# A change to a kernel

A Trainium2 kernel in raw Bass. Each change is traced through the code before it is run; then its result is given, and at the end why.

## The inputs

From the reference program:

~~~python
D_MODEL = 1024
BATCH = 1
SEQ = 512
DEPTH = 2
N_A_LAYERS = DEPTH // 2
N_B_LAYERS = DEPTH - N_A_LAYERS
D_FF = 2816
RMS_EPS = 1e-6
RWKV_HEAD = 64
RWKV_HEADS = D_MODEL // RWKV_HEAD
DECAY_LORA = 64
AAA_LORA = 64
GATE_LORA = 128
GN_EPS = 64e-5
ATT_HEAD = 64
Q_HEADS = D_MODEL // ATT_HEAD
KV_HEADS = 4
GROUP = Q_HEADS // KV_HEADS
WINDOW = 128
BLOCK = 128
KV_WIDTH = KV_HEADS * ATT_HEAD
MASK_VALUE = -1e30
DEPTH_2 = 1
SB_HEADS = 8
SB_HEAD_DIM = 64
SB_WIDTH = SB_HEADS * SB_HEAD_DIM
MLA_HEADS = 8
MLA_NOPE_DIM = 64
MLA_ROPE_DIM = 32
MLA_V_DIM = 64
MLA_Q_RANK = 384
MLA_KV_RANK = 256
MLA_WIDTH = MLA_HEADS * MLA_V_DIM
MLA_QK_DIM = MLA_NOPE_DIM + MLA_ROPE_DIM
Q_BLOCK = 128
ROPE_BASE = 10000.0
EPS = 1e-6
SPLITS = (SB_WIDTH, SB_WIDTH, SB_WIDTH, SB_WIDTH,
          MLA_Q_RANK, MLA_KV_RANK, MLA_ROPE_DIM, MLA_WIDTH,
          D_MODEL, D_MODEL)
IN_WIDTH = int(sum(SPLITS))
SPLIT_POINTS = tuple(int(v) for v in np.cumsum(SPLITS)[:-1])
def setup_inputs(seed=0):
    out = dict(first_inputs(seed))
    for name, value in second_inputs(seed + 1).items():
        if name != "x":
            out[name + "_2"] = value
    return out
def setup_inputs(seed=0):
    import zlib
    import numpy as np
    out = dict(_drawn_inputs(seed))
    spreads = {}
    factors = {'rwkv_w1': 8.0,
     'rwkv_w2': 8.0,
     'attn_b_q': 5.999,
     'attn_sinks': 3.903,
     'b_ada_2': 8.0,
     'norm_gain_2': 8.0,
     'q_norm_gain_2': 8.0,
     'w_uq_2': 8.0,
     'kv_norm_gain_2': 8.0,
     'w_ukv_2': 4.923,
     'w_branch_b_2': 4.798,
     'final_norm_gain_2': 2.786}
    for name, (base, spread) in spreads.items():
        noise = np.random.default_rng([zlib.crc32(name.encode()), seed]).standard_normal(out[name].shape)
        drawn = base * np.exp(spread * noise) if base else spread * noise
        out[name] = __import__('jax').numpy.asarray(drawn.astype(out[name].dtype))
    for name, factor in factors.items():
        out[name] = (out[name] * factor).astype(out[name].dtype)
    return out
~~~

## The kernel

This version passes the check below. Parts that the changes do not touch are left out, as marked.

~~~python
from contextlib import ExitStack
import numpy as np
import concourse.bass as bass
from concourse import mybir
ALU = mybir.AluOpType
ACT = mybir.ActivationFunctionType
F32 = mybir.dt.float32
F32R = mybir.dt.float32r
P = 128
T = 512
D = 1024
KT = D // P
FF = 2816
FT = FF // P
UC = 512
RS = 4
RW = 4
TT = T // P
# ... lines 19 to 21 left out
HEADS = D // 64
KV = 256
# ... lines 24 to 30 left out
FB = FF * 2 // UC
SETB, SETA = 1, 0
# ... lines 33 to 35 left out
def ffn_units(w_in, w_out):
    half = UC // 2
    gate, up = w_in[:, :FF].reshape(D, FB, half), w_in[:, FF:].reshape(D, FB, half)
# ... lines 39 to 90 left out
def program(nc, xT, weights, vectors, masks_in, gather_in, spread_in, rows_in, window_in, ada_in, pos_in, rope_in, fold_in,
            tri_in, mask_a_in, mask_b_in, out):
    n_units = weights.shape[0]
    with ExitStack() as ctx:
# ... lines 95 to 108 left out
        bank = [[ctx.enter_context(nc.psum_tensor(f"bank{s}{m}", [P, T], F32)) for m in range(4)] for s in range(2)]
        h = sb("h", [P, KT, T])
        w_raw = sb("w_raw", [P, RS, UC])
        w_hi = sb("w_hi", [P, RW, UC], F32R)
        w_lo = sb("w_lo", [P, RW, UC], F32R)
# ... lines 114 to 117 left out
        sq = sb("sq", [P, 2, T])
        acc = sb("acc", [P, T])
# ... lines 120 to 122 left out
        rstd = sb("rstd", [P, T])
        x_hi = sb("x_hi", [P, KT, T], F32R)
        x_lo = sb("x_lo", [P, KT, T], F32R)
# ... lines 126 to 132 left out
        gather = sb("gather", [P, KT, 32])
# ... lines 134 to 142 left out
        w_lo_ready = sem("w_lo_ready")
        w_used = sem("w_used")
# ... lines 145 to 171 left out
        def tile_products(pe, outs, ms, hi, lo, first, last, n, i=None, per=0, tell=None):
            pe.wait_ge(w_lo_ready, count(n + 1, i, per))
            s = n % RW
            for m in ms:
                c = slice(m * P, (m + 1) * P)
                pe.matmul(outs[m], w_hi[:, s, c], hi, start=first, stop=False)
                pe.matmul(outs[m], w_hi[:, s, c], lo, start=False, stop=False)
                done = pe.matmul(outs[m], w_lo[:, s, c], hi, start=False, stop=last)
                if tell is not None and m < ms[-1]:
                    done.then_inc(tell, 1)
            return done
        def unit_products(pe, outs, hi, lo, first, last, n, i=None, per=0, tell=None):
            tile_products(pe, outs, range(len(outs)), hi, lo, first, last, n, i, per, tell).then_inc(w_used, 1)
# ... lines 185 to 196 left out
        def vcol(name, k):
            return vec[:, VEC.at[name] + k:VEC.at[name] + k + 1]
# ... lines 199 to 204 left out
            def tell(self, *label):
                self.told = self.told % len(self.at) + 1
                assert self.at[label] == self.told, (label, self.told)
                return self.sem, 1
        sq_last = sb("sq_last", [P, T], at=where["diag"])
# ... lines 210 to 252 left out
        def sums_of(pe, out, src, first, last):
            for t in range(TT):
                done = pe.matmul(out[:, t * 64:(t + 1) * 64], src[:, t * P:(t + 1) * P], ones[:, 0:64], start=first and t == 0, stop=last and t == TT - 1,
                                 skip_group_check=True)
# ... lines 257 to 278 left out
        def norm_wide(pe, nm, out):
            pe.wait_ge(rinv_ready, nm.index + 1)
            for t in range(TT):
                done = pe.matmul(out[:, t * P:(t + 1) * P], rinv[:, t:t + 1].to_broadcast([P, P]), ident[:], start=True, stop=True)
            done.then_inc(wide_ready, 1)
# ... lines 284 to 303 left out
        acc_ff, acc_hf, tmp_hf = (sb(n, [P, T], at=where["x_lo"] + (4 + j) * 4 * T) for j, n in enumerate(("acc_ff", "acc_hf", "tmp_hf")))
        base, ms, root2, inv2 = (sb(n, [P, TT]) for n in ("base", "ms", "root2", "inv2"))
# ... lines 306 to 415 left out
                dve.scalar_tensor_tensor(out=ms[:], in0=ms[:], scalar=1.0 / D, in1=base[:], op0=ALU.mult, op1=ALU.add).then_inc(*iv.tell("ms"))
# ... lines 417 to 419 left out
        x_hi_ready = sem("x_hi_ready")
        x_lo_ready = sem("x_lo_ready")
        rstd_ready = sem("rstd_ready")
# ... lines 423 to 448 left out
        def ffn_tensor(pe, s):
            odd = 1 - s.even
            def block(b, set_, n, i=None, k0=0):
                for k in range(k0, KT):
# ... lines 453 to 460 left out
                    if b == 0:
                        pe.wait_ge(x_lo_ready, s.x0 + k + 1)
# ... lines 463 to 488 left out
        def input_parts_scalar(act, s, updates):
            for k in range(KT):
# ... lines 491 to 495 left out
                act.activation(x_hi[:, k, :], h[:, k, :], ACT.Copy, scale=vcol(gain, k)).then_inc(x_hi_ready, 1)
                square(act, s.pre, k, h[:, k, :])
            if s.kv is not None:
                for k in range(KT):
                    act.wait_ge(w_used, s.kv + k + 1)
                    act.activation(x_hi[:, k, :], h[:, k, :], ACT.Copy, scale=vcol(s.gain_in, k)).then_inc(x_hi_ready, 1)
        def input_low(dve, s, k, gain, x0):
            dve.wait_ge(x_hi_ready, x0 + k + 1)
            dve.scalar_tensor_tensor(out=x_lo[:, k, :], in0=h[:, k, :], scalar=vcol(gain, k),
                                     in1=x_hi[:, k, :].bitcast(F32), op0=ALU.mult, op1=ALU.subtract).then_inc(x_lo_ready, 1)
# ... lines 506 to 523 left out
        def ffn_scalar(act, s):
            norm_root(act, s.pre, bank[s.pre_at][0], D)
            act.wait_ge(wide_ready, s.pre.index + 1)
            act.activation(rstd[:], bank[s.pre_at][1][:], ACT.Copy).then_inc(rstd_ready, 1)
            def block(b, i=None):
# ... lines 529 to 531 left out
                for p in range(2):
# ... lines 533 to 535 left out
                    act.activation(o, u_buf[:, p, :], ACT.Copy).then_inc(mid_hi_ready, 1)
# ... lines 537 to 541 left out
        def ffn_vector(dve, s):
# ... lines 543 to 547 left out
            def block(b, set_, i=None):
                dve.wait_ge(w_used, count(s.u0 + (b + 1) * KT, i, 2 * KT))
                dve.wait_ge(rstd_ready, s.rs + 1)
                for p in range(2):
                    dve.tensor_tensor(g_buf[:, p, :], bank[set_][p][:], rstd[:], ALU.mult).then_inc(bank_read, 1)
                for p in range(2):
                    if b:
                        dve.wait_ge(mid_lo_ready, count(s.mid0 + 2 * b + p - 1, i, 4))
                    dve.tensor_tensor(u_buf[:, p, :], bank[set_][2 + p][:], rstd[:], ALU.mult).then_inc(bank_read, 1)
# ... lines 557 to 588 left out
        u_arr = sb("u_arr", [P, KT, T + 1], at=where["s_arr"] + 4 * KT * T)
        tg_hi = sb("tg_hi", [P, T], F32R, at=where["u_arr"] + 16448)
        tg_lo = sb("tg_lo", [P, T], F32R, at=where["tg_hi"] + 4 * T)
        assert where["tg_lo"] + 4 * T <= where["mid_hi"] + 2 * 4 * FT * T
        a_arr = sb("a_arr", [P, KT, T], at=where["f"])
        wa_hi = sb("wa_hi", [P, T], F32R)
        wa_lo = sb("wa_lo", [P, T], F32R)
        reset = sb("reset", [P, T])
        omu = sb("omu", [P, 7 * KT])
        head_a = sb("head_a", [P, T])
        head_b = sb("head_b", [P, T], at=where["rstd"])
# ... lines 600 to 606 left out
        t_cum = sb("t_cum", [P, T], at=where["tg_lo"] + 4 * T)
        t_mid = sb("t_mid", [P, T], at=where["tg_lo"] + 8 * T)
        t_em = sb("t_em", [P, T], at=where["wa_hi"])
        t_kk = sb("t_kk", [P, T], at=where["acc"])
        t_gate = sb("t_gate", [P, T], at=where["diag"])
        rk = [sb(f"rk_{home}", [P, T], at=where[home]) for home in ("acc", "reset", "diag", "rstd")]
        r_gather = sb("r_gather", [P, KT, HEADS])
        segments = sb("segments", [P, KT, 8])
        start = sb("start", [P, 2, CHUNKS])
        def chunks(t):
            return t.rearrange("p (c t) -> p c t", t=CH)
# ... lines 618 to 623 stand in the diff
            return v_arr[:, k if k < 4 else k % 2, T:] if k < 6 else grown[k - 6][:]
        at_ = [where["x_hi"]]
        def pair_buffer(name, shape):
            t = sb(name, shape, at=at_[0])
            at_[0] += 4 * int(np.prod(shape[1:]))
            assert at_[0] <= where["x_hi"] + 2 * 4 * KT * T
            return t
        def core_buffer(name, shape, home, shift=0):
            return sb(name, shape, at=where[home] + shift)
        invs = [core_buffer(f"inv{p}", [P, 2, 8, CH], "u_arr", 4096 * p) for p in range(2)]
        solved, mixed_a, turned = (core_buffer(n, [P, 2, 8, P], "x_hi", a) for a, n in ((4096, "solved"), (16384, "mixed_a"), (24576, "turned")))
        mab = core_buffer("mab", [P, 2, 8, CH], "x_hi", 12288)
        z_mat, e_mat = (core_buffer(n, [P, 2, 8, CH], home) for n, home in (("z_mat", "sq"), ("e_mat", "wa_hi")))
        state = core_buffer("state", [P, 2, 8, CH], "u_arr", 8192)
        keys_own = core_buffer("keys_own", [P, 3, 16 * CH], "diag")
        k_tok, mrk, mak = (keys_own[:, w, :].rearrange("p (u n t) -> p u n t", u=2, t=CH) for w in range(3))
        beside = core_buffer("beside", [P, 2, (where["tg_lo"] + 4 * T - where["u_arr"] - 12288) // 4], "u_arr", 12288)
        b_tok, mrb = (beside[:, w, 0:16 * CH].rearrange("p (u n t) -> p u n t", u=2, t=CH) for w in range(2))
        assert where["tg_lo"] + 4 * T + 4096 <= where["masks"] and where["wa_lo"] == where["wa_hi"] + 4 * T
        assert where["rstd"] == where["diag"] + 4 * T and where["x_hi"] == where["diag"] + 4096
        class Rwkv:
            def __init__(self, first_unit, x_tiles, updates):
                self.x0, self.h0 = x_tiles, KT * updates
                self.n_lora = first_unit
                self.n_k = first_unit + KT
                self.n_lora2 = self.n_k + 2 * KT
                self.n_r = self.n_lora2 + 4
                self.n_v = self.n_r + 2 * KT
                self.n_g = self.n_v + 2 * KT
                self.u1 = self.n_g + 2
                self.rows = KT
                self.end = self.u1 + 2 * KT
                self.pre, self.post, self.post_at = Norm(KT, ODD), Norm(KT, (6, 7), late=True), SETA
                self.rs, self.inner = new_rstd(), False
                self.gain_in, self.gain_out, self.bias, self.half = "norm02", "norm03", None, 1.0
        u_ready = sem("u_ready")
        mix_ready = sem("mix_ready")
# ... lines 661 to 676 stand in the diff
            return (s.n_k, s.n_r)[q // KT - 1] + KT + q % KT + 1
        all_banks = bank[SETA] + bank[SETB]
        R_BANKS = ([0, 1, 2, 3], [4, 5, 6, 0])
        V_BANKS = ([1, 2, 3, 4], [5, 6, 3, 4])
        WIDE = all_banks[7]
        WIDE_AT = {1: 0, 3: 1, 6: 2, 11: 3, 17: 4, 23: 5, 26: 6, 29: 7}
        def rwkv_tensor(pe, s):
            sa, sb_ = bank[SETA], bank[SETB]
            for k in each:
                n = s.n_lora + k
                pe.wait_ge(w_lo_ready, n + 1)
                pe.wait_ge(*ra("u_hi", k))
                for m in range(4):
                    c, t = slice(m * P, (m + 1) * P), slice(1 - m // 2, T + 1 - m // 2)
                    pe.matmul(sb_[m][:], w_hi[:, n % RW, c], u_hi[:, k, t], start=k == 0, stop=False)
                    pe.matmul(sb_[m][:], w_lo[:, n % RW, c], u_hi[:, k, t], start=False, stop=False)
                if k == KT - 1:
                    sum_square(pe, s.pre, k, sa[0])
                    norm_sums(pe, s.pre, sa[0])
                pe.wait_ge(*rv("u_lo", k))
                for m in range(4):
                    c, t = slice(m * P, (m + 1) * P), slice(1 - m // 2, T + 1 - m // 2)
                    done = pe.matmul(sb_[m][:], w_hi[:, n % RW, c], u_lo[:, k, t], start=False, stop=k == KT - 1)
# ... lines 700 to 724 stand in the diff
                if k == 0:
                    pe.wait_ge(*ra("a", 7))
                pe.matmul(WIDE[:], spread[g, k, :], head_b[g, :], start=True, stop=True).then_inc(*rp.tell("wide", k))
            units = 0
            for b, free, late in ((0, ra("a", 3), None), (1, ra("a", 7), ra("r", 0))):
                outs = [all_banks[n] for n in R_BANKS[b]]
                pe.wait_ge(*free)
                for k in each:
                    n = s.n_r + b * KT + k
                    if b == 0:
                        pe.wait_ge(x_lo_ready, s.x0 + KT + k + 1)
                    pe.wait_ge(w_lo_ready, n + 1)
                    for m, o in enumerate(outs):
                        if late and m == 3 and k == 0:
                            pe.wait_ge(*late)
                        c = slice(m * P, (m + 1) * P)
                        pe.matmul(o[:], w_hi[:, n % RW, c], x_hi[:, k, :], start=k == 0, stop=False)
                        pe.matmul(o[:], w_hi[:, n % RW, c], x_lo[:, k, :], start=False, stop=False)
                        done = pe.matmul(o[:], w_lo[:, n % RW, c], x_hi[:, k, :], start=False, stop=k == KT - 1)
                    done.then_inc(w_used, 1)
# ... lines 745 to 747 left out
            for b, free, late in ((0, ra("r", 3), ra("r", 4)), (1, ra("r", 7), None)):
                outs = [all_banks[n] for n in V_BANKS[b]]
                pe.wait_ge(*free)
                for k in each:
                    n = s.n_v + b * KT + k
                    if b == 0:
                        pe.wait_ge(x_lo_ready, s.x0 + 2 * KT + k + 1)
                    pe.wait_ge(w_lo_ready, n + 1)
                    for t, o in enumerate(outs):
                        if k == 0 and b == 0 and t == 3:
                            pe.wait_ge(*late)
                        if k == 0 and b == 1 and t >= 2:
                            pe.wait_ge(*ra("v", 0, t))
                        c = slice(t * P, (t + 1) * P)
                        pe.matmul(o[:], x_hi[:, k, c], w_hi[:, n % RW, :], start=k == 0, stop=False)
                        pe.matmul(o[:], x_lo[:, k, c], w_hi[:, n % RW, :], start=False, stop=False)
                        done = pe.matmul(o[:], x_hi[:, k, c], w_lo[:, n % RW, :], start=False, stop=k == KT - 1)
                    done.then_inc(w_used, 1)
# ... lines 766 to 768 left out
        def rwkv_scalar(act, s):
            act.wait_ge(*rv("zero"))
            act.activation(u_hi[:, :, 0:1], u_arr[:, :, 0:1], ACT.Copy).then_inc(*ra.tell("zero_hi"))
            for k in each:
                act.wait_ge(h_ready, s.h0 - KT + k + 1)
                act.activation(u_hi[:, k, 1:T + 1], h[:, k, :], ACT.Copy, scale=vcol(s.gain_in, k)).then_inc(*ra.tell("u_hi", k))
                square(act, s.pre, k, h[:, k, :])
            norm_root(act, s.pre, bank[SETA][0], D)
# ... lines 777 to 797 stand in the diff
            act.activation(tg_raw, tg_raw, ACT.Sigmoid).then_inc(*ra.tell("g_in"))
            act.wait_ge(*ra("g_in"))
            act.activation(wa_hi[:], wa_raw, ACT.Copy).then_inc(*ra.tell("wa_hi"))
            act.activation(tg_hi[:], tg_raw, ACT.Copy).then_inc(*ra.tell("tg_hi"))
            def norm_square(k):
                act.wait_ge(*ra("k", k))
                act.activation(square_of(k), k_arr[:, k, :], ACT.Square, scale=vcol("k_k", k)).then_inc(*ra.tell("sq", k))
            act.wait_ge(w_used, s.n_k + KT)
            for m in range(4):
                act.activation(k_arr[:, m, :], bank[SETA][m][:], ACT.Copy).then_inc(*ra.tell("k", m))
# ... lines 808 to 818 stand in the diff
                if j == 2:
                    act.wait_ge(*rp("sums"))
                    act.activation(head_a[:], bank[SETA][0][:], ACT.Sqrt).then_inc(*ra.tell("norm"))
                act.wait_ge(w_used, s.n_lora2 + j + 1)
                arr, name, bias = ((s_arr, "sg", "w0"), (a_arr, "a", "a0"))[j // 2]
# ... lines 824 to 834 stand in the diff
                if k >= 4:
                    act.wait_ge(*rv("R", k - 4 if k < 6 else k - 2))
                act.activation(grown_of(k), t_mid[:], ACT.Exp, scale=-KAPPA).then_inc(*ra.tell("Ep", k))
                act.activation(t_em[:], t_mid[:], ACT.Exp, scale=KAPPA).then_inc(*ra.tell("Em", k))
                act.activation(start[:, k % 2, :], middle(t_cum), ACT.Exp, scale=KAPPA).then_inc(*ra.tell("E0", k))
                act.wait_ge(*rv("fl", k))
                act.activation(fac[:, k, 0:CHUNKS - 1], fac_log[:, k, 0:CHUNKS - 1], ACT.Exp, scale=-KAPPA).then_inc(*ra.tell("fac", k))
            def r_out(b):
                act.wait_ge(w_used, s.n_r + (b + 1) * KT)
                for m in range(4):
                    act.activation(r_arr[:, 4 * b + m, :], all_banks[R_BANKS[b][m]][:], ACT.Copy).then_inc(*ra.tell("r", 4 * b + m))
            def v_out(b):
# ... lines 847 to 853 stand in the diff
            factors(2)
            r_out(0)
            for q in range(16, 19):
                tile(q)
            factors(3)
            r_out(1)
# ... lines 860 to 867 stand in the diff
        def rwkv_vector(dve, s):
            update_f(dve, f0, 0)
            dve.memset(u_arr[:, :, 0:1], 0.0).then_inc(*rv.tell("zero"))
            dve.wait_ge(*rv("zero"))
            dve.tensor_copy(u_lo[:, :, 0:1], u_arr[:, :, 0:1]).then_inc(*rv.tell("zero_lo"))
            for k in each:
                update_h(dve, f0, k)
                if k + 1 < KT:
                    update_f(dve, f0, k + 1)
                dve.wait_ge(*ra("u_hi", k))
                dve.scalar_tensor_tensor(out=u_lo[:, k, 1:T + 1], in0=h[:, k, :], scalar=vcol(s.gain_in, k), in1=u_hi[:, k, 1:T + 1].bitcast(F32),
                                         op0=ALU.mult, op1=ALU.subtract).then_inc(*rv.tell("u_lo", k))
                add_square(dve, s.pre, k)
            norm_inverse(dve, s.pre)
            dve.memset(reset[:], 1.0).then_inc(*rv.tell("reset"))
            dve.wait_ge(*rv("reset"))
            dve.memset(reset[:].rearrange("p (c t) -> p c t", t=CH)[:, :, 0:1], 0.0).then_inc(*rv.tell("reset0"))
            dve.memset(gn_eps[:], 64e-5).then_inc(*rv.tell("gn_eps"))
            dve.memset(block[:], 0.0).then_inc(*rv.tell("block", 0))
            dve.wait_ge(*rv("block", 0))
            for j in range(2):
                r = slice(64 * j, 64 * j + 64)
                dve.memset(block[r, r], 1.0 / 64).then_inc(*rv.tell("block", 1 + j))
# ... lines 891 to 899 stand in the diff
                if name == "now":
                    dve.tensor_tensor(o, bank[SETB][j][:], rstd[:], ALU.mult).then_inc(*rv.tell(name, j))
                elif name == "back":
                    dve.tensor_tensor(shifted[:, 1:T], bank[SETB][2 + j][:, 1:T], rstd[:, 0:T - 1], ALU.mult).then_inc(*rv.tell(name, j))
                else:
                    dve.wait_ge(*rv("back", j))
                    dve.tensor_tensor(o[:, 1:T], o[:, 1:T], shifted[:, 1:T], ALU.add).then_inc(*rv.tell(name, j))
            def mixing(q):
# ... lines 908 to 931 stand in the diff
            for q in range(KT, 2 * KT):
                tile(q)
            def prepare(k):
                dve.wait_ge(*ra("sg", k))
                if k:
                    dve.wait_ge(*ra("E0", k - 1))
                dve.tensor_tensor_scan(t_cum[:], reset[:], s_arr[:, k, :], 0.0, ALU.mult, ALU.add).then_inc(*rv.tell("cum", k))
                dve.wait_ge(*rv("cum", k))
# ... lines 940 to 943 left out
                if k == 0:
                    dve.wait_ge(*ra("norm"))
# ... lines 946 to 948 left out
                dve.wait_ge(*rp("wide", k))
# ... lines 950 to 953 left out
                dve.wait_ge(*ra("gate", k))
# ... lines 955 to 957 left out
                dve.wait_ge(*ra("E0", k))
# ... lines 959 to 966 left out
            def queries(k):
                dve.wait_ge(*ra("r", k))
                dve.wait_ge(*ra("Ep", k))
# ... lines 970 to 985 left out
        QUADS = KT // 2
# ... lines 987 to 1048 left out
        def core_tensor(pe, s):
# ... lines 1050 to 1076 left out
            for st in STAGES:
                name, m = st[0:2]
                if name == "bonus":
                    pe.wait_ge(*rg("gather", m))
                    pe.wait_ge(*cv("rk", m))
                    pe.matmul(z_bank[0][0:HEADS, :], r_gather[:, m, :], rk[RK_AT[m]][:], start=m == 0, stop=m == KT - 1).then_inc(*cp.tell(*st))
                elif name == "first":
# ... lines 1084 to 1095 left out
                    else:
                        pe.wait_ge(*ra("v", 1, TT - 1))
# ... lines 1098 to 1147 left out
                elif name == "gq":
# ... lines 1149 to 1151 left out
                    tokens((one, other)[u], u, [(lambda p, j, q: solved[half(p), u, slot(j, q), CH:], beside)]).then_inc(*cp.tell(*st))
                elif name == "go":
                    u = st[2]
                    pe.wait_ge(*cv("gq", m, u, 3))
                    tokens((one, other)[u], u, [(lambda p, j, q: values(m, u, p, j, q), keys_own),
                                                (lambda p, j, q: solved[half(p), u, slot(j, q), 0:CH], beside)]).then_inc(*cp.tell(*st))
# ... lines 1158 to 1252 left out
                elif name == "g_var":
                    sums = other[0] if m < QUADS - 2 else group_banks(m, x_bank, one)[0]
# ... lines 1255 to 1277 left out
                elif name == "out":
# ... lines 1279 to 1281 left out
                    pe.wait_ge(x_lo_ready, s.x0 + len(X_ORDER) + m + 1)
# ... lines 1283 to 1288 left out
        rg = Steps("rwkv_pool", [("omu", 0), ("omu", 1)] + [("segment", j) for j in range(8)] + [("fold", k) for k in each] + [("gather", k) for k in each])
        def lora_pool(pool, s):
# ... lines 1291 to 1293 left out
            pool.tensor_scalar(omu[:, 0:6 * KT], vec[:, mu0:mu0 + 6 * KT], -1.0, 1.0, ALU.mult, ALU.add).then_inc(*rg.tell("omu", 0))
            pool.tensor_scalar(omu[:, 6 * KT:], vec[:, ka:ka + KT], -1.0, 1.0, ALU.mult, ALU.add).then_inc(*rg.tell("omu", 1))
            pool.wait_ge(*rg("omu", 1))
            for j, i in enumerate(SEGMENTS):
                source = omu[:, i * KT:(i + 1) * KT] if j < 4 else vec[:, VEC.at[f"mu{i}"]:VEC.at[f"mu{i}"] + KT]
                pool.tensor_copy(segments[:, :, j:j + 1], source.unsqueeze(2)).then_inc(*rg.tell("segment", j))
            for k in each:
                def fold(pool, raw):
                    if raw is None:
                        pool.wait_ge(*rg("fold", k))
                        return
                    if k == 0:
                        pool.wait_ge(*rg("segment", 7))
                    columns = raw.rearrange("p (g c) -> p g c", c=64)
# ... lines 1308 to 1315 stand in the diff
            for u in two:
                if m:
                    pool.wait_ge(*cp("x", m - 1, 5, u))
                for p in two:
                    pool.tensor_copy(invs[p][:, u], masks[:, EYE:EYE + 1, :].to_broadcast([P, 8, CH])).then_inc(*cg.tell("blank", m, u, p))
        def core_pool(pool, s):
            for m in range(QUADS):
                if m:
                    blank(pool, m)
                else:
                    pool.wait_ge(w_used, s.n_v + 2 * KT)
# ... lines 1327 to 1345 left out
            for k in GATED[0]:
                pool.wait_ge(x_hi_ready, s.x0 + len(X_ORDER) + k + 1)
                pool.tensor_tensor(x_lo[:, k, :], a_arr[:, k, :], x_hi[:, k, :].bitcast(F32), ALU.subtract).then_inc(x_lo_ready, 1)
        def core_scalar(act, s):
            z_bank, x_bank, one, other = bank[SETA][0:2], bank[SETA][2:4], bank[SETB][0:2], bank[SETB][2:4]
            for st in STAGES:
                name, m = st[0:2]
                if st == ("bonus", KT - 1):
                    act.wait_ge(*cp(*st))
                    act.activation(head_a[0:HEADS, :], z_bank[0][0:HEADS, :], ACT.Copy).then_inc(*ca.tell(*st, 0))
                if name in ON_ACT:
                    act.wait_ge(*cp(*st))
                if name == "first":
# ... lines 1359 to 1361 left out
                    for j in two:
                        if j:
                            act.wait_ge(*cv(*st, 1))
                        act.activation(mab[half(p), :, 4 * j:4 * j + 4, :], by_tile((z_bank if p else x_bank)[j][half(1 - p), :]), ACT.Copy).then_inc(*ca.tell(*st, j))
                elif name == "solve":
                    for u in two:
                        act.activation(flat(solved[:, u, 0:4, :]), (one, other)[u][0][:], ACT.Copy).then_inc(*ca.tell(*st, u))
                elif name == "x":
# ... lines 1370 to 1372 left out
                    for p in two:
                        if l < 5:
                            act.activation(invs[p][:, u], eight(x_bank[1 - p][:]), ACT.Copy).then_inc(*ca.tell(*st, p))
                        else:
                            act.activation(turned[half(1 - p), u, :, half(p)], eight(x_bank[1 - p][half(1 - p), :]), ACT.Copy).then_inc(*ca.tell(*st, p))
                elif name == "go":
                    u = st[2]
                    for n, (w, p) in enumerate((w, p) for w in two for p in two):
                        act.activation(pair_chunks((k_arr, a_arr)[w], 2 * m + u, p), part((one, other)[u][p], w), ACT.Copy).then_inc(*ca.tell(*st, n))
                elif name in ("a_tok", "b_tok", "k_tok"):
                    for u in two:
                        o = {"a_tok": mixed_a[:, u, :, CH:], "b_tok": b_tok[:, u], "k_tok": k_tok[:, u]}[name].rearrange("p (j q) t -> p q j t", j=2)
                        source = (one if name == "b_tok" else other)[u]
                        act.activation(o, source[:].rearrange("p (q j t) -> p q j t", j=2, t=CH), ACT.Copy).then_inc(*ca.tell(*st, u))
                elif name == "link":
                    c = st[2]
                    for u in two:
                        act.activation(state[half(0), u, c + 1, :], z_bank[0][half(0), chunk(u)], ACT.Copy,
                                       scale=fac[half(0), 2 * m + u, c:c + 1]).then_inc(*ca.tell(*st, u))
                elif name == "g_vt":
                    for u in two:
                        act.activation(bonus_home(m, u), (x_bank if m == QUADS - 1 else other)[u][:], ACT.Copy).then_inc(*ca.tell(*st, u))
# ... lines 1395 to 1398 left out
                elif name == "g_var":
                    sums = other[0] if m < QUADS - 2 else group_banks(m, x_bank, one)[0]
                    act.activation(s_arr[0:HEADS, 2 * m, :], sums[0:HEADS, :], ACT.Sqrt, bias=gn_eps[0:HEADS, :], scale=1.0 / 64).then_inc(*ca.tell(*st, 0))
                elif name == "gated":
                    for i, k in enumerate(GATED[m]):
                        act.wait_ge(*cv("gated", m, i))
                        act.activation(x_hi[:, k, :], a_arr[:, k, :], ACT.Copy).then_inc(x_hi_ready, 1)
        def core_vector(dve, s):
            z_bank, x_bank, one, other = bank[SETA][0:2], bank[SETA][2:4], bank[SETB][0:2], bank[SETB][2:4]
            dve.wait_ge(*ra("v", 1, TT - 1))
            for st in STAGES:
# ... lines 1410 to 1474 left out
                elif name == "g_rec":
                    dve.wait_ge(*ca("g_var", m, 0))
                    dve.reciprocal(s_arr[0:HEADS, 2 * m + 1, :], s_arr[0:HEADS, 2 * m, :]).then_inc(*cv.tell(*st, 0))
# ... lines 1478 to 1488 left out
                elif name == "gated":
                    dve.wait_ge(w_used, s.n_g + 1 + min(m, 1))
                    for i, k in enumerate(GATED[m]):
                        dve.wait_ge(*cv("g_rstd", k // 2, 2 + k % 2))
                        dve.tensor_tensor(a_arr[:, k, :], a_arr[:, k, :], bank[SETB][k % 4][:], ALU.mult).then_inc(*cv.tell(*st, i))
                elif name == "low" and m:
                    if m == 1:
                        dve.wait_ge(x_lo_ready, s.x0 + len(X_ORDER) + len(GATED[0]))
# ... lines 1497 to 1590 left out
        def swa_tensor(pe, s):
            sa, sb_ = bank[SETA], bank[SETB]
# ... lines 1593 to 1643 left out
            for i in ITERATIONS:
# ... lines 1645 to 1653 left out
                for b, k in output[i - STEPS:i - STEPS + 1] if STEPS <= i < STEPS + 4 else output[4:] if i == STEPS + 4 else ():
                    set_ = (SETA, SETB)[b]
# ... lines 1656 to 1716 left out
        def swa_vector(dve, s):
            sa, sb_ = bank[SETA], bank[SETB]
# ... lines 1719 to 1732 left out
            def low(r):
                dve.wait_ge(x_hi_ready, s.x0 + KT + r + 1)
                dve.tensor_tensor(x_lo[:, r, :], sb_[2 + r % 2][:], x_hi[:, r, :].bitcast(F32), ALU.subtract).then_inc(x_lo_ready, 1)
# ... lines 1736 to 1740 left out
            for i in ITERATIONS:
                for a in step_at(i, 0):
# ... lines 1743 to 1747 left out
                    for j in two:
                        for t in two:
                            done = dve.tensor_tensor_reduce(out=score[a % 4][:, j, t, :], in0=sa[2 * x + j][:, t * 2 * P:(t + 1) * 2 * P], in1=window[:, 2 * x + t, :],
                                                            scale=0.125, scalar=rows[:, KV + 2 * r + j:KV + 2 * r + j + 1], op0=ALU.add, op1=ALU.max,
# ... lines 1752 to 1878 left out
        def second_tensor(pe, s):
            sa, sb_ = bank[SETA], bank[SETB]
# ... lines 1881 to 1923 left out
        def second_vector(dve, s):
# ... lines 1925 to 1938 left out
            def step(name, before, out_, *a):
# ... lines 1940 to 1965 left out
        def stick_tensor(pe, s):
            sa, sb_ = bank[SETA], bank[SETB]
# ... lines 1968 to 1973 left out
            def beside(n):
                b, k = n // KT, n % KT
                if b and k == 0:
                    pe.wait_ge(*pa(BESIDE[b - 1][0], 3))
                unit_products(pe, [o[:] for o in sa], x_hi[:, k, :], x_lo[:, k, :], k == 0, k == KT - 1, s.n_in + len(PROJ) * KT + n)
# ... lines 1979 to 2061 left out
        def latent_tensor(pe, s):
            sa, sb_ = bank[SETA], bank[SETB]
# ... lines 2064 to 2116 left out
        def latent_vector(dve, s):
            sa, sb_ = bank[SETA], bank[SETB]
            def low(name, nm, src, hi, lo, tiles):
                for k in range(tiles):
                    dve.wait_ge(*la(f"c{name}_hi", k))
                    dve.scalar_tensor_tensor(out=lo[:, k, :], in0=src[:, k, :], scalar=vcol(f"{name}_norm2", k), in1=hi[:, k, :].bitcast(F32),
                                             op0=ALU.mult, op1=ALU.subtract).then_inc(*lv.tell(f"c{name}_lo", k))
                    add_square(dve, nm, k)
# ... lines 2125 to 2194 left out
        def mla_vector(dve, s):
            s_bank, t_bank, o_bank = bank[SETB][0:3], bank[SETA][0:3], bank[SETB][3]
            dve.wait_ge(mask_loaded, 16)
            dve.wait_ge(w_used, s.n_a)
# ... lines 2199 to 2247 left out
        def branch_tensor(pe, s):
            sa, sb_ = bank[SETA], bank[SETB]
# ... lines 2250 to 2255 left out
            for b, set_ in enumerate((sa, sb_)):
                pe.wait_ge(*bv_("a", 4 * b + 3))
                for k in range(4):
                    pe.wait_ge(x_lo_ready, s.x0 + KT + k + 1)
                    unit_products(pe, [o[:] for o in set_], x_hi[:, 4 + k, :], x_lo[:, k, :], k == 0, k == 3, s.n_b + 4 * b + k)
            for b, set_ in enumerate((sa, sb_)):
                pe.wait_ge(*bv_("sum", 4 * b + 3))
                for k in each:
                    if b == 0:
                        pe.wait_ge(x_lo_ready, s.x0 + KT + 4 + k + 1)
# ... lines 2266 to 2271 left out
        def branch_scalar(act, s):
            act.wait_ge(*mv("o", 7))
            for k in range(4):
                act.activation(x_hi[:, 4 + k, :], mla_z[:, k, :], ACT.Copy).then_inc(x_hi_ready, 1)
            for k in each:
                if k == 4:
                    act.wait_ge(w_used, s.n_out)
                act.wait_ge(*bv_("sum", k))
                act.activation(x_hi[:, k, :], gate_a[:, k, :], ACT.Copy).then_inc(x_hi_ready, 1)
# ... lines 2281 to 2284 left out
        def branch_vector(dve, s):
            sets = (bank[SETA], bank[SETB])
            for k in range(4):
                dve.wait_ge(x_hi_ready, s.x0 + KT + k + 1)
                dve.tensor_tensor(x_lo[:, k, :], mla_z[:, k, :], x_hi[:, 4 + k, :].bitcast(F32), ALU.subtract).then_inc(x_lo_ready, 1)
            for k in each:
                dve.wait_ge(w_used, s.n_a + 4 * (k // 4 + 1))
                dve.tensor_tensor(gate_a[:, k, :], sets[k // 4][k % 4][:], gate_a[:, k, :], ALU.mult).then_inc(*bv_.tell("a", k))
            for b in two:
                for k in range(4 * b, 4 * b + 4):
                    dve.wait_ge(w_used, s.n_b + 4 * (b + 1))
# ... lines 2296 to 2298 left out
                for k in range(4 * b, 4 * b + 4):
                    dve.wait_ge(x_hi_ready, s.x0 + KT + 4 + k + 1)
                    dve.tensor_tensor(x_lo[:, (k + 4) % KT, :], gate_a[:, k, :], x_hi[:, k, :].bitcast(F32), ALU.subtract).then_inc(x_lo_ready, 1)
            for k in each:
                dve.wait_ge(w_used, s.n_out + KT * (k // 4 + 1))
# ... lines 2304 to 2314 left out
        mix = Rwkv(f0.end, KT, 1)
# ... lines 2316 to 2323 left out
        def _(sp):
# ... lines 2325 to 2330 left out
            with sp.Fori(1, n_units // RS) as i:
                for j in range(RS):
                    sp.wait_ge(w_lo_ready, i * RS + (j - RS + 1))
                    load_unit(sp, j, i)
            for n in range(n_units // RS * RS, n_units):
                sp.wait_ge(w_lo_ready, n - RS + 1)
# ... lines 2337 to 2342 left out
        def _(pool):
# ... lines 2344 to 2349 left out
            for n in range(RW):
                split_unit(pool, n)
            core_at = mix.n_g + RW
            assert core_at % RW == 0 and mix.n_lora % RW == 0
            with pool.Fori(0, mix.n_lora // RW - 1) as i:
                for j in range(RW):
                    split_unit(pool, RW + j, i)
            lora_pool(pool, mix)
            ahead = (mix.n_v + KT - mix.n_k) // RW + 1
            with pool.Fori(0, ahead) as i:
# ... lines 2360 to 2365 stand in the diff
            core_pool(pool, mix)
            def split_units(first, end):
                rounds = (end - first) // RW
                with pool.Fori(0, rounds) as i:
                    for j in range(RW):
                        split_unit(pool, first + j, i)
                for n in range(first + rounds * RW, end):
                    split_unit(pool, n)
            swa_at, mla_at = swa.u1 + RW, second.n_a + RW
# ... lines 2375 to 2477 left out
def host(i):
# ... lines 2479 to 2494 left out
    gather, spread = heads_tables()
# ... lines 2496 to 2510 left out
~~~

## The check

Each version is built for the chip and then run in the instruction-level simulator with its race detector on. The run must end, and the outputs must be finite and agree with the reference within bounds. A version can fail by a data race, a semaphore race, a deadlock, NaN or inf, wrong values, a read of memory that it has not written, or a refusal by the build. The simulator fills memory that was never written with NaN and refuses most reads of bytes that still belong to an earlier tile. The race detector takes semaphore waits and drains, with what follows from them, as order. Queue order serves between TensorE's matmuls and transposes, except in the row-tile case below; on another engine it does not order a compute instruction's write after an earlier compute instruction's read, whatever the distance. It also counts as data races, when nothing orders them, two engines on one PSUM bank and 32-partition quadrant, reads included; two matmuls from different row tiles of one tiling mode into one bank and quadrant; and two Pool instructions in which different Q7 cores both read or both write the same 16 partitions, the cores being counted from each operand's start partition. A wait on an engine's compute instruction covers its earlier compute instructions. Most reads of SBUF or PSUM bytes last written under another tensor's name are refused, padding included.

## Change 1, to the kernel above

~~~diff
--- before.py
+++ after.py
@@ -618,6 +618,8 @@
         def middle(t):
             return chunks(t[:])[:, :, CH // 2 - 1:CH // 2]
         grown = [sb(f"grown{j}", [P, T], at=where["u_arr"] + 12288 + 4 * T * j) for j in range(2)]
+        def mix_at(q):
+            return sq[:, q % 2, :] if q % 4 < 2 or q >= KT else (acc, sq_last)[q % 2][:]
         def square_of(k):
             return v_arr[:, k, 0:T] if k < 4 else v_arr[:, k - 4, T:]
         def grown_of(k):
@@ -661,16 +663,18 @@
         mixed = sem("mixed")
         each = range(KT)
         quad = [range(4), range(4, 8)]
+        V_OUT = (2, 3, 0, 1), range(TT)
         FACTORS = ("gate", "Ep", "Em", "E0", "fac")
         rp = Steps("rwkv_pe", ["sums"] + [("wide", k) for k in each])
         ra = Steps("rwkv_act", ["zero_hi"] + [("u_hi", k) for k in each] + ["w_in", "g_in", "wa_hi", "tg_hi"] +
                    [(n, m) for n in ("k", "sq") for m in range(4)] + [(n, m) for n in ("k", "sq") for m in range(4, KT)] + [("sg", m) for m in each] + ["norm"] + [("a", m) for m in each] +
                    [(n, k) for k in range(3) for n in FACTORS] + [("r", m) for m in range(4)] + [(n, 3) for n in FACTORS] +
-                   [("r", m) for m in range(4, KT)] + [(n, k) for k in (4, 5) for n in FACTORS] + [("v", 0, t) for t in range(TT)] +
+                   [("r", m) for m in range(4, KT)] + [(n, 4) for n in FACTORS] + [("gate", 5)] + [("v", 0, t) for t in V_OUT[0]] + [(n, 5) for n in FACTORS[1:]] +
                    [(n, k) for k in (6, 7) for n in FACTORS] + [("v", 1, t) for t in range(TT)])
         PREP = "cum cm fl kk k2 b K B A0 A".split()
+        LORA_IN = [("now", 0), ("back", 0), ("now", 1), ("back", 1), ("in", 0), ("in", 1)]
         rv = Steps("rwkv_dve", ["zero", "zero_lo"] + [("u_lo", k) for k in each] + ["reset", "reset0", "gn_eps"] + [("block", n) for n in range(3)] +
-                   [(n, j) for j in range(2) for n in ("now", "back", "in")] + ["wa_lo", "tg_lo"] +
+                   LORA_IN + ["wa_lo", "tg_lo"] +
                    [(n, 0) for n in PREP[:3]] + ["max", "rec"] + [(n, 0) for n in PREP[3:]] + [(n, k) for k in (1, 2) for n in PREP] + [("R", k) for k in range(3)] + [(n, k) for k in range(3, KT) for n in PREP + ["R"]])
         X_ORDER = [(i, k) for i in (2, 0, 3) for k in each]
         def x_free(s, q):
@@ -700,25 +704,46 @@
                 done.then_inc(w_used, 1)
                 if k < KT - 1:
                     sum_square(pe, s.pre, k, sa[0])
-            norm_wide(pe, s.pre, sa[1])
-            pe.wait_ge(rstd_ready, s.rs + 1)
-            for b, set_ in enumerate((SETA, SETB)):
-                if b:
-                    pe.wait_ge(*rv("back", 1))
-                for k in each:
-                    if b == 0:
-                        pe.wait_ge(x_lo_ready, s.x0 + k + 1)
-                    unit_products(pe, [o[:] for o in bank[set_]], x_hi[:, k, :], x_lo[:, k, :], k == 0, k == KT - 1, s.n_k + b * KT + k)
+            norm_wide(pe, s.pre, sa[3])
+            def keys_early(k):
+                n = s.n_k + k
+                pe.wait_ge(w_lo_ready, n + 1)
+                pe.wait_ge(x_hi_ready, s.x0 + k + 1)
+                for m in range(4):
+                    if k == 0 and m == 3:
+                        pe.wait_ge(rstd_ready, s.rs + 1)
+                    c = slice(m * P, (m + 1) * P)
+                    pe.matmul(sa[m][:], w_hi[:, n % RW, c], x_hi[:, k, :], start=k == 0, stop=False)
+                    pe.matmul(sa[m][:], w_lo[:, n % RW, c], x_hi[:, k, :], start=False, stop=False)
+                pe.wait_ge(x_lo_ready, s.x0 + k + 1)
+                for m in range(4):
+                    done = pe.matmul(sa[m][:], w_hi[:, n % RW, m * P:(m + 1) * P], x_lo[:, k, :], start=False, stop=k == KT - 1)
+                done.then_inc(w_used, 1)
+            for k in each:
+                keys_early(k)
+            pe.wait_ge(*rv("back", 1))
+            for k in each:
+                unit_products(pe, [o[:] for o in sb_], x_hi[:, k, :], x_lo[:, k, :], k == 0, k == KT - 1, s.n_k + KT + k)
+            def low_rank(j, ms):
+                return tile_products(pe, [o[:] for o in (sa, sb_)[j % 2]], ms, wa_hi[:], wa_lo[:], True, True, s.n_lora2 + j)
             pe.wait_ge(*rv("wa_lo"))
-            for j, free in enumerate((ra("k", 3), ra("k", 7), ra("norm"), ra("sg", 7))):
-                if j == 2:
-                    pe.wait_ge(*ra("sg", 0))
-                    for k in each:
-                        g = slice(32 * (k % 4), 32 * (k % 4) + 32)
-                        done = pe.matmul(sa[0][g, :], gather[:, k, :], square_of(k), start=k < 4, stop=k >= 4, skip_group_check=True)
-                    done.then_inc(*rp.tell("sums"))
-                pe.wait_ge(*free)
-                unit_products(pe, [o[:] for o in bank[(SETA, SETB)[j % 2]]], wa_hi[:], wa_lo[:], True, True, s.n_lora2 + j)
+            pe.wait_ge(*ra("k", 3))
+            low_rank(0, range(4)).then_inc(w_used, 1)
+            pe.wait_ge(*ra("k", 7))
+            low_rank(1, range(4)).then_inc(w_used, 1)
+            pe.wait_ge(*ra("sg", 0))
+            for k in each:
+                g = slice(32 * (k % 4), 32 * (k % 4) + 32)
+                done = pe.matmul(sa[0][g, :], gather[:, k, :], square_of(k), start=k < 4, stop=k >= 4, skip_group_check=True)
+            done.then_inc(*rp.tell("sums"))
+            pe.wait_ge(*ra("sg", 3))
+            low_rank(2, (1, 2, 3))
+            pe.wait_ge(*ra("sg", 6))
+            low_rank(3, (0, 1, 2))
+            pe.wait_ge(*ra("norm"))
+            low_rank(2, (0,)).then_inc(w_used, 1)
+            pe.wait_ge(*ra("sg", 7))
+            low_rank(3, (3,)).then_inc(w_used, 1)
             def wide(k):
                 pe.wait_ge(*(rv("kk", k - 1) if k else rv("rec")))
                 g = slice(32 * (k % 4), 32 * (k % 4) + 32)
@@ -777,21 +802,28 @@
             def mix(q):
                 i, k = X_ORDER[q]
                 act.wait_ge(u_ready, k + 1)
-                if q >= 2:
+                if q >= KT + 2:
                     act.wait_ge(x_lo_ready, s.x0 + q - 1)
-                act.activation(sq[:, q % 2, :], u_arr[:, k, 0:T], ACT.Copy, scale=vcol(f"mu{i}", k)).then_inc(mix_ready, 1)
+                elif q >= 4:
+                    act.wait_ge(x_lo_ready, s.x0 + min(q, KT) - 3 + 2 * (q >= KT))
+                act.activation(mix_at(q), u_arr[:, k, 0:T], ACT.Copy, scale=vcol(f"mu{i}", k)).then_inc(mix_ready, 1)
+            def high(q):
+                act.wait_ge(mixed, q + 1)
+                if q >= KT:
+                    act.wait_ge(w_used, x_free(s, q))
+                act.activation(x_hi[:, q % KT, :], mix_at(q), ACT.Copy).then_inc(x_hi_ready, 1)
             def tile(q):
                 if q + 1 < len(X_ORDER):
                     mix(q + 1)
-                act.wait_ge(mixed, q + 1)
-                if q >= KT:
-                    act.wait_ge(w_used, x_free(s, q))
-                act.activation(x_hi[:, q % KT, :], sq[:, q % 2, :], ACT.Copy).then_inc(x_hi_ready, 1)
+                high(q)
             mix(0)
-            act.wait_ge(u_ready, 1)
-            act.activation(rstd[:], bank[SETA][1][:], ACT.Copy).then_inc(rstd_ready, 1)
-            for q in each:
-                tile(q)
+            act.wait_ge(u_ready, 2)
+            act.activation(rstd[:], bank[SETA][3][:], ACT.Copy).then_inc(rstd_ready, 1)
+            high(0)
+            mix(1)
+            for q in range(1, KT):
+                mix(q + 1)
+                high(q)
             act.wait_ge(*rv("in", 0))
             act.activation(wa_raw[0:64, :], wa_raw[0:64, :], ACT.Tanh).then_inc(*ra.tell("w_in"))
             act.wait_ge(*rv("in", 1))
@@ -808,11 +840,13 @@
             act.wait_ge(*rv("tg_lo"))
             for m in range(4):
                 norm_square(m)
-            for q in range(KT, 2 * KT):
+            for q in range(KT, 2 * KT - 2):
                 tile(q)
             act.wait_ge(w_used, s.n_k + 2 * KT)
             for m in range(4):
                 act.activation(k_arr[:, 4 + m, :], bank[SETB][m][:], ACT.Copy).then_inc(*ra.tell("k", 4 + m))
+            for q in range(2 * KT - 2, 2 * KT):
+                tile(q)
             for m in range(4):
                 norm_square(4 + m)
             for j in range(4):
@@ -824,11 +858,13 @@
                 for m in range(4):
                     k = 4 * (j % 2) + m
                     act.activation(arr[:, k, :], bank[(SETA, SETB)[j % 2]][m][:], ACT.Sigmoid, bias=vcol(bias, k)).then_inc(*ra.tell(name, k))
-            def factors(k):
+            def factors(k, beside=None):
                 act.wait_ge(*ra("a", k))
                 if k:
                     act.wait_ge(*rv("k2", k - 1))
                 act.activation(t_gate[:], a_arr[:, k, :], ACT.Identity, scale=vcol("k_a", k), bias=omu[:, 6 * KT + k:6 * KT + k + 1]).then_inc(*ra.tell("gate", k))
+                if beside:
+                    beside()
                 act.wait_ge(*rv("cm", k))
                 if k:
                     act.wait_ge(*rv("A", k - 1))
@@ -847,7 +883,7 @@
                 act.wait_ge(w_used, s.n_v + (b + 1) * KT)
                 if b:
                     act.wait_ge(*rv("R", 5))
-                for t in range(TT):
+                for t in V_OUT[b]:
                     act.activation(v_arr[:, t, b * T:(b + 1) * T], all_banks[V_BANKS[b][t]][:], ACT.Copy).then_inc(*ra.tell("v", b, t))
             factors(0)
             factors(1)
@@ -860,8 +896,7 @@
             for q in range(19, 24):
                 tile(q)
             factors(4)
-            factors(5)
-            v_out(0)
+            factors(5, lambda: v_out(0))
             factors(6)
             factors(7)
             v_out(1)
@@ -891,9 +926,9 @@
             dve.wait_ge(wide_ready, s.pre.index + 1)
             def u_tile(k):
                 dve.scalar_tensor_tensor(out=u_arr[:, k, 1:T + 1], in0=h[:, k, :], scalar=vcol(s.gain_in, k),
-                                         in1=rstd[:] if k else bank[SETA][1][:], op0=ALU.mult, op1=ALU.mult).then_inc(u_ready, 1)
+                                         in1=rstd[:] if k > 1 else bank[SETA][3][:], op0=ALU.mult, op1=ALU.mult).then_inc(u_ready, 1)
             def lora_in(step):
-                name, j = (("now", 0), ("back", 0), ("in", 0), ("now", 1), ("back", 1), ("in", 1))[step]
+                name, j = LORA_IN[step]
                 o, shifted = (wa_raw, tg_raw)[j], v_arr[:, 2 + j, 0:T]
                 if step == 0:
                     dve.wait_ge(w_used, s.n_k)
@@ -908,24 +943,32 @@
                 i, k = X_ORDER[q]
                 dve.wait_ge(mix_ready, q + 1)
                 dve.wait_ge(u_ready, k + 1)
-                dve.scalar_tensor_tensor(out=sq[:, q % 2, :], in0=u_arr[:, k, 1:T + 1], scalar=omu[:, i * KT + k:i * KT + k + 1],
-                                         in1=sq[:, q % 2, :], op0=ALU.mult, op1=ALU.add).then_inc(mixed, 1)
+                dve.scalar_tensor_tensor(out=mix_at(q), in0=u_arr[:, k, 1:T + 1], scalar=omu[:, i * KT + k:i * KT + k + 1],
+                                         in1=mix_at(q), op0=ALU.mult, op1=ALU.add).then_inc(mixed, 1)
             def tile(q):
                 if q + 1 < len(X_ORDER):
                     mixing(q + 1)
+                low(q)
+            def low(q):
                 dve.wait_ge(x_hi_ready, s.x0 + q + 1)
-                dve.tensor_tensor(x_lo[:, q % KT, :], sq[:, q % 2, :], x_hi[:, q % KT, :].bitcast(F32),
+                dve.tensor_tensor(x_lo[:, q % KT, :], mix_at(q), x_hi[:, q % KT, :].bitcast(F32),
                                   ALU.subtract).then_inc(x_lo_ready, 1)
             u_tile(0)
+            u_tile(1)
             dve.wait_ge(*rg("omu", 1))
             mixing(0)
             dve.wait_ge(rstd_ready, s.rs + 1)
-            for q in each:
-                if q + 1 < KT:
-                    u_tile(q + 1)
+            u_tile(2)
+            low(0)
+            mixing(1)
+            for q in range(1, KT):
+                if q + 2 < KT:
+                    u_tile(q + 2)
                 tile(q)
-                if 1 <= q < 7:
-                    lora_in(q - 1)
+                if 2 <= q < 6:
+                    lora_in(q - 2)
+            lora_in(4)
+            lora_in(5)
             dve.wait_ge(*ra("tg_hi"))
             dve.tensor_tensor(wa_lo[:], wa_raw, wa_hi[:].bitcast(F32), ALU.subtract).then_inc(*rv.tell("wa_lo"))
             dve.tensor_tensor(tg_lo[:], tg_raw, tg_hi[:].bitcast(F32), ALU.subtract).then_inc(*rv.tell("tg_lo"))
@@ -1308,8 +1351,6 @@
                     factors_ = segments[:, k, :].unsqueeze(2).to_broadcast([P, 8, 64])
                     pool.tensor_tensor(columns, columns, factors_, ALU.mult).then_inc(*rg.tell("fold", k))
                 split_unit(pool, s.n_lora + k, fold=fold)
-            for k in each:
-                pool.tensor_scalar(r_gather[:, k, :], gather[:, k, 0:HEADS], vcol("r_k", k), None, ALU.mult).then_inc(*rg.tell("gather", k))
         def blank(pool, m):
             if m == 0:
                 pool.wait_ge(mixed, len(X_ORDER))
@@ -2360,6 +2401,8 @@
                 for j in range(RW):
                     split_unit(pool, mix.n_k + j, i)
             blank(pool, 0)
+            for k in each:
+                pool.tensor_scalar(r_gather[:, k, :], gather[:, k, 0:HEADS], vcol("r_k", k), None, ALU.mult).then_inc(*rg.tell("gather", k))
             with pool.Fori(0, (core_at - mix.n_k) // RW - ahead) as i:
                 for j in range(RW):
                     split_unit(pool, mix.n_k + ahead * RW + j, i)
~~~

### Trace

1. Hunks in order.
 - 618: `mix_at(q)`. For q<8 it cycles sq[0], sq[1], `acc`, `sq_last`; from q=8 it uses sq alone.
 - 661: `V_OUT`; `ra` puts v(0,·) in order 2,3,0,1 after gate 5; `rv` takes `LORA_IN`.
 - 700: wide norm goes to sa[3]; `keys_early`; low-rank units 2 and 3 are split by bank.
 - 777: ACT waits in `mix`, order of rstd/high/mix.
 - 808: k4..7 evacuated before tiles 14 and 15.
 - 824, 847, 860: `v_out(0)` runs inside `factors(5)` after its gate.
 - 891, 908: DVE does two u_tiles from PSUM, and lora_in runs in a new order.
 - 1308, 2360: the r_gather products move on Pool to after `blank(pool, 0)`.

2. Buffers of `mix_at`. q=0..9 map to sq0, sq1, acc, sq_last, sq0, sq1, acc, sq_last, sq0, sq1. Is each reuse ordered? The wait is `x_lo_ready >= x0 + min(q,KT)-3+2*(q>=KT)`.
 - q=4 needs 1 (low(0)), q=5 needs 2, q=6 needs 3, q=7 needs 4. Each is exactly the previous holder's low.
 - q=8 and q=9 both wait for 7, while the holders are q=4 and q=5 (5 and 6 needed).
 - q=10 takes the other branch, 9, which is low(8), the holder of sq0. q=23 waits 22, which is low(21).
 - low(q) waits `x_hi_ready >= x0+q+1`, so ACT's own read in high(q) is also finished. Both readers are covered.

3. First writes of `acc` and `sq_last`. q=2 and q=3 have no x_lo wait. Could PE still be reading the squares of the pre norm? mix waits `u_ready`. u_tile(0) follows `wide_ready`, and norm_wide follows sum_square and norm_sums on PE, so those reads are done. `acc` and `sq_last` are written by ACT under the names that DVE and ACT then read. `t_kk` and `t_gate` later cover those bytes; their writers act after k evacuation and many x_lo waits, past low(7).

4. ACT against DVE at the start. ACT: mix(0), wait u_ready 2, rstd, high(0), mix(1), then mix(2), high(1), ... mix(8), high(7). DVE: u_tile 0, u_tile 1, mixing(0), wait rstd, u_tile 2, low(0), mixing(1), then for q=1: u_tile 3, mixing(2), low(1).
 - mixing(0) needs only mix(0) and omu; high(0) needs mixed 1; low(0) needs x_hi 1; mix(1) needs u_ready 2, already there. mix(2) needs u_ready 3, given before low(0).
 - Middle trip: mix(5), before high(4), needs low(1). DVE reaches low(1) after mixing(2), which is fed by mix(2). It advances.
 - Last: mix(8) needs low(6), which DVE does after mixing(7); mix(7) and high(6) precede mix(8) on ACT. Then DVE tile(7) does mixing(8) and low(7) with mix(8) and high(7). No cycle.

5. Bank sa[3]. norm_wide writes it; u_tile(0) and u_tile(1) read it on DVE; ACT reads it for rstd. Do the two readers meet? ACT waits `u_ready >= 2`, so both DVE reads are done, and u_tile(2) onwards reads rstd after `rstd_ready`. PE next writes sa[3] at k=0, m=3 after `rstd_ready`. The `x_hi_ready` wait already covers it, since high(0) follows rstd on ACT. sa[0], read by norm_root, is covered by the same wait.

6. `keys_early`. Each m has its own bank. The first matmul at k=0 has start, the last at k=7 has stop; the w_lo·x_hi and w_hi·x_lo terms are all present. `w_used` goes up once per unit, after the last read of its slots. k_arr 0..3 is evacuated after `w_used >= n_k+KT`. The second block on sb waits `back`,1.

7. LORA_IN. Steps 0..3 run at q=2..5, steps 4 and 5 after tile 7.
 - Order now0, back0, now1, back1: by back1 all four sb reads are done, so the PE wait still covers every sb bank.
 - in0 waits back0, whose completion covers now0; in1 waits back1, covering now1.
 - PE's second block depends on back1 at q=5, and not on tile 8, so no circle. ACT waits in0 after high(7); DVE gets there after tile(7), which needs only mix(8) and high(7).
 - The `rv` list equals that program order.

8. k evacuation before tiles 14 and 15. ACT waits `n_k+2*KT`; PE's second block reads x_hi and x_lo of the first mix only, so it does not need tile 14. tile(13) has already issued mix(14). mix(16) needs low(14), and DVE tile(14) needs mix(15) and high(14), both earlier. The `ra` list has k4..7 then sq4..7, and tile tells nothing on `ra`, so the assert holds.

9. Low-rank split.
 - After `sg`,0 the sums go to sa[0]. sa[1..3] are written after `sg`,3, whose reads were of those banks.
 - sb[0..2] after `sg`,6: sg 4, 5, 6 read sb[0..2], while sg 7 reads sb[3], another bank.
 - sa[0] after `norm`, then sb[3] after `sg`,7.
 - Is `w_used` miscounted because unit 3's products begin before unit 2 ends? Unit 2 increments first, in low_rank(2,(0,)), and unit 3 in low_rank(3,(3,)). ACT's `n_lora2+3` thus means all four banks of unit 2, and `+4` all of unit 3.
 - Does unit 3's weight need unit 2's slot? With RW=4, unit n_lora2+3 takes the slot of n_lora2-1, long free. `norm` needs only sums, told earlier. No deadlock.

10. `v_out(0)` inside `factors(5)`. ACT now waits `w_used >= n_v+KT` before Ep 5. Does V block 0 need anything ACT does after that? Its late waits are r3 and r4. WIDE_AT places wide(5) at 23, waiting kk 4. ACT has passed k2 4 before gate 5, and kk 4 precedes k2 4 in `rv`, so it is available. wide(6) at 26 lies past the 8 units of block 0. Its x tiles' highs precede factors(4) on ACT. The position of low(23) on DVE is in lines left out. The `ra` list (gate 5, v 2,3,0,1, Ep 5...) matches the calls.

11. V order. V_BANKS[0] is 1,2,3,4, so t=2 and t=3 free banks 3 and 4, which V block 1 takes at t=2 and t=3 after `v`,0,2 and `v`,0,3. Banks 5 and 6 wait r7. Core waits `v`,1,3, the last, covering all. v_arr[:, t, 0:T] held the squares, read before the sums told. Clear.

12. r_gather on Pool. `blank(0)` waits mixed 24. Pool's `ahead` loop is (16+4+16+8)//4+1 = 12 rounds, 48 units, up to n_v+11, needing w_used n_v+8; that is V block 0, which does not use r_gather. `bonus` waits `gather`,m. Pool reaches it without the core. `rg` keeps gather last. Operands start at partition 0, so each core stays on its own partitions. Neither operand is PSUM, which the Trainium skill forbids to GpSimd.

13. No fault stands. The riskiest access is PE's early overwrite of the banks: sa[0..2] before an explicit rstd wait, closed by `pe.wait_ge(x_hi_ready, s.x0 + k + 1)`, and sb[0..2] while sg 7 is read, closed by `ra("sg", 6)` and distinct banks. Next is `v_out(0)` in factors(5), closed by k2 4. The forecast is a pass, with small doubt left for the unseen DVE schedule.

Verdict before the run: it passes the check (chance of passing: 88 in 100).

### Result

The version passed the check.

## Why change 1 passed

A near version failed with a data race:

~~~text
PsumBankConflict: PSUM bank conflict (core 0): Activation READ(bank03) and the earlier DVE READ(bank03) both use PSUM bank 3, partitions 0-31, and nothing orders them: the earlier instruction is DVE instruction #154 and engine Activation is only synchronized with DVE instructions through #153.
[cut]
~~~

From that version to this one:

~~~diff
--- before.py
+++ after.py
@@ -713,5 +713,4 @@
                     if k == 0 and m == 3:
                         pe.wait_ge(rstd_ready, s.rs + 1)
-                        pe.wait_ge(u_ready, 3)
                     c = slice(m * P, (m + 1) * P)
                     pe.matmul(sa[m][:], w_hi[:, n % RW, c], x_hi[:, k, :], start=k == 0, stop=False)
@@ -819,7 +818,8 @@
                 high(q)
             mix(0)
+            act.wait_ge(u_ready, 2)
+            act.activation(rstd[:], bank[SETA][3][:], ACT.Copy).then_inc(rstd_ready, 1)
+            high(0)
             mix(1)
-            high(0)
-            act.activation(rstd[:], bank[SETA][3][:], ACT.Copy).then_inc(rstd_ready, 1)
             for q in range(1, KT):
                 mix(q + 1)
@@ -927,5 +927,5 @@
             def u_tile(k):
                 dve.scalar_tensor_tensor(out=u_arr[:, k, 1:T + 1], in0=h[:, k, :], scalar=vcol(s.gain_in, k),
-                                         in1=rstd[:] if k > 2 else bank[SETA][3][:], op0=ALU.mult, op1=ALU.mult).then_inc(u_ready, 1)
+                                         in1=rstd[:] if k > 1 else bank[SETA][3][:], op0=ALU.mult, op1=ALU.mult).then_inc(u_ready, 1)
             def lora_in(step):
                 name, j = LORA_IN[step]
@@ -949,4 +949,6 @@
                 if q + 1 < len(X_ORDER):
                     mixing(q + 1)
+                low(q)
+            def low(q):
                 dve.wait_ge(x_hi_ready, s.x0 + q + 1)
                 dve.tensor_tensor(x_lo[:, q % KT, :], mix_at(q), x_hi[:, q % KT, :].bitcast(F32),
@@ -956,7 +958,9 @@
             dve.wait_ge(*rg("omu", 1))
             mixing(0)
-            for q in each:
-                if q == 1:
-                    dve.wait_ge(rstd_ready, s.rs + 1)
+            dve.wait_ge(rstd_ready, s.rs + 1)
+            u_tile(2)
+            low(0)
+            mixing(1)
+            for q in range(1, KT):
                 if q + 2 < KT:
                     u_tile(q + 2)
~~~

The tight place is bank `sa[3]`, which holds the wide norm. DVE reads it in `u_tile(0)` and `u_tile(1)`; ACT reads it to fill `rstd`. `act.wait_ge(u_ready, 2)` puts ACT's read after both. `rstd[:] if k > 1` keeps `u_tile(2)` off the bank, and it runs after `dve.wait_ge(rstd_ready, s.rs + 1)`.

The near version read the bank in `u_tile(2)` as well (`k > 2`), before any `rstd_ready` wait on DVE. ACT had passed only `u_ready` 2, in `mix(1)`, and `mixed` 1, in `high(0)`, when it read the bank. DVE order is `u_tile(0)`, `u_tile(1)`, `mixing(0)`, `u_tile(2)`, so #153 is likely `mixing(0)` and #154 `u_tile(2)`. The near version's `pe.wait_ge(u_ready, 3)` guarded PE's overwrite and did not order ACT's read.

The rule: two engines on one bank and 32-partition quadrant must be ordered, reads included. The message applies it, and the Trainium skill's PSUM page says ScalarE and VectorE reads collide on trn2. PE's later write is ordered too: `x_hi_ready` comes from `high(0)`, which follows ACT's `rstd` copy.

The trace in hindsight. Step 5 decided it: "ACT waits `u_ready >= 2`, so both DVE reads are done", with the later tiles reading `rstd`. That is the ordering the near version lacked. Recounted: `mix(8)` waits 7, which is `low(6)`; `ahead` is 44//4+1 = 12 rounds, 48 units, ending at n_v+11. Step 13 ranked other accesses as riskiest, though step 5 had already closed this one. Step 3 leans on the left-out norm code, step 10 on left-out unit counting and the place of `low(23)`, step 12 on part of the left-out Pool code. The pass settles these for the simulator only; a chip was not run.

To carry over. When a change lets a second engine read a PSUM bank directly while another copies it out, count the bank's readers and check that each one on another engine is ordered before or after the copy, since two reads of one bank and quadrant also collide.
